# A change to a kernel

A Trainium2 kernel in Tile. Each change is traced through the code before it is run; then its result is given, and at the end why.

## The inputs

From the reference program:

~~~python
D_MODEL = 2048
BATCH = 1
SEQ = 256
DEPTH = 1
CHUNK = 64
Q_BLOCK = 128
N_MEM = 256
EPS = 1e-6
D_FF = 5504
MLA_HEADS = 8
QK_NOPE = 128
QK_ROPE = 64
V_HEAD = 128
Q_LORA = 512
KV_LORA = 256
ROPE_THETA = 10000.0
RWKV_HEADS = 16
RWKV_HEAD = 64
RWKV_WIDTH = RWKV_HEADS * RWKV_HEAD
DECAY_LORA = 64
A_LORA = 64
GATE_LORA = 128
LNX_EPS = 64e-5
MEM_HEADS = 4
MEM_HEAD = 256
N_BRANCH = 2
MLA_COLS = Q_LORA + KV_LORA + QK_ROPE
RWKV_COLS = 3 * RWKV_WIDTH + DECAY_LORA + A_LORA + GATE_LORA
GATE_COLS = N_BRANCH * D_MODEL
IN_COLS = MLA_COLS + RWKV_COLS + GATE_COLS
kernel_name = 'hybrid_mla_rwkv7_gated_macaron_layer'
~~~

The reference program's inputs, by name, type and shape:

~~~text
x: float32 [1, 256, 2048]
mem: float32 [1, 256, 2048]
positions: int32 [1, 256]
n_ffn1_pre: float32 [1, 2048]
n_ffn1_post: float32 [1, 2048]
w_ffn1_gate: float32 [1, 2048, 5504]
w_ffn1_up: float32 [1, 2048, 5504]
w_ffn1_down: float32 [1, 5504, 2048]
n_mix_pre: float32 [1, 2048]
n_mix_post: float32 [1, 2048]
w_in: float32 [1, 2048, 8256]
b_gate: float32 [1, 4096]
n_q_lat: float32 [1, 512]
w_uq: float32 [1, 512, 1536]
n_kv_lat: float32 [1, 256]
w_ukv: float32 [1, 256, 2048]
w_oa: float32 [1, 1024, 2048]
mu_shift: float32 [1, 3328]
w0: float32 [1, 1024]
w_w2: float32 [1, 64, 1024]
a0: float32 [1, 1024]
w_a2: float32 [1, 64, 1024]
w_g2: float32 [1, 128, 1024]
k_k: float32 [1, 1024]
k_a: float32 [1, 1024]
r_k: float32 [1, 16, 64]
lnx_w: float32 [1, 1024]
lnx_b: float32 [1, 1024]
w_ob: float32 [1, 1024, 2048]
w_o: float32 [1, 2048, 2048]
n_x_pre: float32 [1, 2048]
n_x_post: float32 [1, 2048]
n_mem: float32 [1, 2048]
w_cq: float32 [1, 2048, 1024]
w_ckv: float32 [1, 2048, 2048]
w_co: float32 [1, 1024, 2048]
n_ffn2_pre: float32 [1, 2048]
n_ffn2_post: float32 [1, 2048]
w_ffn2_gate: float32 [1, 2048, 5504]
w_ffn2_up: float32 [1, 2048, 5504]
w_ffn2_down: float32 [1, 5504, 2048]
~~~

## The kernel

This version passes the check below. Parts that the changes do not touch are left out, as marked.

~~~python
import math
from contextlib import ExitStack, contextmanager
import numpy as np
import concourse.bass as bass
import concourse.tile as tile
from concourse import mybir
from concourse.masks import make_identity
from concourse._compat import with_exitstack
F32 = mybir.dt.float32
F32R = mybir.dt.float32r
I32 = mybir.dt.int32
AF = mybir.ActivationFunctionType
ALU = mybir.AluOpType
AX = mybir.AxisListType
PSUM = bass.MemoryType.PSUM
P = 128
D = 2048
T = 256
NT = T // P
KD = D // P
DFF = 5504
KF = DFF // P
EPS = 1e-6
WT = 1024
RING = 3
SLOT = WT + 128
STILL = (64, 32)
SKEW = 4
SPIN = 7
BEFORE = 6
LEAD = 100
FIRST = 1000000
TOK_US, CH_US = 0.65, 0.33
SPAIRS = range(2, 10)
WIDE, EARLY = 34, 36
def _wide_order():
    rest = [k for k in range(WIDE) if k // 2 not in SPAIRS]
    out, rest = rest[:3], rest[3:]
    for i in SPAIRS:
        out.append((2 * i, 2 * i + 1))
        out, rest = out + rest[:2], rest[2:]
    assert not rest
    return out
COLS = {}
def _col_layout():
    off = 0
    for name, n in (
        ("n_ffn1_pre", 16), ("n_mix_pre", 16), ("n_x_pre", 16), ("n_mem", 16), ("n_ffn2_pre", 16),
        ("n_q_lat", 4), ("n_kv_lat", 2), ("mu_r", 8), ("mu_k", 8), ("mu_wa", 1), ("mu_g", 1),
        ("w0", 8), ("a0", 8), ("k_k", 8), ("k_a", 8), ("r_k", 8),
    ):
        COLS[name] = (off, n)
        off += n
    return off
NCOL = _col_layout()
CHUNK = 32
NC = T // CHUNK
GP = 4
HEADS_G = 2 * GP
PAIRS = 2 * GP
LNX_EPS = 64e-5
KAPPA = math.exp(-0.5)
TWO_PI_PARTS = (6.28125, 1.93500518798828125e-3, 2.0 * math.pi - 6.28125 - 1.93500518798828125e-3)
ROUND_MAGIC = 1.5 * 2.0 ** 23
CST = {"gram": 128, "sel": GP * HEADS_G}
NCST = sum(CST.values())
def _constants():
    out = {}
# ... lines 69 to 75 stand in the diff
    m[:64, 192:] = -1.0e30
    inv = 10000.0 ** (-np.arange(32) / 32.0)
    return np.concatenate([out[n] for n in CST], axis=1), m, np.tile(inv.astype(np.float32), (P, 1))
class Halves:
    def __init__(self, pool, name):
        self.pool, self.name, self.tiles = pool, name, {}
    def __call__(self, t, s):
        i, o = divmod(s.start, 1024)
        if i not in self.tiles:
            self.tiles[i] = self.pool.tile([P, NT, 1024], F32, tag="yh", name=self.name, bufs=2)
        return self.tiles[i][:, t, o : o + s.stop - s.start]
class Quarters:
    def __init__(self, tiles, a=None):
        self.tiles, self.a = tiles, a
    def __getitem__(self, i):
        p, k, *rest = i
        if k == slice(None):
            return Quarters(self.tiles, rest[0])
        if self.a is not None:
            rest = [self.a] + rest
        if isinstance(k, slice):
            q, o = divmod(k.start, 4)
            return self.tiles[q][(p, slice(o, o + k.stop - k.start), *rest)]
        return self.tiles[k // 4][(p, k % 4, *rest)]
def quarters(pool, name="hT"):
    return Quarters([pool.tile([P, 4, 2, T], F32R, tag="hT", name=name, bufs=4) for _ in range(4)])
class Passage:
    def __init__(self, L, gain, spill=None, keep=None):
        self.L, self.gain, self.spill = L, gain, spill if keep is None else keep
        self.wide = spill is not None
        self.h = quarters(L.hpool)
        flat = [x.rearrange("p k a t -> p (k a t)") for x in self.h.tiles[2:]]
        at = lambda i: flat[i // 2][:, i % 2 * WT : (i % 2 + 1) * WT]
        self.slots = [(at(0), at(1)), (at(2), at(3))]
        self.ss = [L.stat.tile([P, 4], F32, tag="ss", name="ss") for _ in range(NT)]
        self.r, self.late = [], []
        self.row = L.lazy_row(lambda: self.r)
        self.parts = self.steps()
    def enter(self):
        self.manual = self.L.tc.manual_schedule(engines={mybir.EngineType.PE})
        self.manual.__enter__()
    def go(self, n):
        for _ in range(n):
            next(self.parts)
    def end(self):
        for _ in self.parts:
            pass
        self.manual.__exit__(None, None, None)
    def transposes(self, t, c, out):
        L = self.L
        s = slice(c * 512, (c + 1) * 512)
        self.moved = self.update(t, s)
        if c > 1:
            L.after(self.moved, self.tiled)
        for j in range(4):
            L.nc.tensor.transpose(out(j), L.X[:, t, (c * 4 + j) * P : (c * 4 + j + 1) * P], L.ident)
        if self.spill is not None:
            L.nc.sync.dma_start(out=self.spill[t * P : (t + 1) * P, s], in_=L.X[:, t, s])
    def squares(self, c, prev):
        L = self.L
        for t in range(NT):
            L.after(L.sumsq(L.X[:, t, c * 512 : (c + 1) * 512], self.ss[t][:, c : c + 1]), prev)
    def tile(self, t, c):
        L = self.L
        ts = slice(t * P, (t + 1) * P)
        pool, tag = (L.pst, "tr") if (c == 0 if self.wide else t == 0) else (L.pss, "sm")
        pts = [pool.tile([P, 2, P], F32, tag=tag, name="tr") for _ in range(2)]
        self.transposes(t, c, lambda j: pts[j % 2][:, j // 2, :])
        for j in range(4):
            k = 4 * c + j
            self.cast, self.tiled = L.split(
                pts[j % 2][:, j // 2, :], self.h[:, k, 0, ts], self.h[:, k, 1, ts], L.col(self.gain, k))
    def both(self, c):
        L = self.L
        pts = [L.pst.tile([P, 2, T], F32, tag="tr", name="tr") for _ in range(2)]
        for t in range(NT):
            self.transposes(t, c, lambda j: pts[j % 2][:, j // 2, t * P : (t + 1) * P])
        for j in range(4):
            k = 4 * c + j
            self.last, L.last_lo = L.split(
                pts[j % 2][:, j // 2, :], self.h[:, k, 0, :], self.h[:, k, 1, :], L.col(self.gain, k))
    def steps(self):
        L = self.L
# ... lines 159 to 184 left out
class Layer:
# ... lines 186 to 228 left out
    def c(self, name, rows=P):
        o = 0
        for n, w in CST.items():
            if n == name:
                return self.cst[:rows, o : o + w]
# ... lines 234 to 253 left out
        at = {0: first, 1: second}
# ... lines 255 to 271 left out
        same = ins.ins.engine == prev.ins.engine
# ... lines 273 to 275 left out
    def weights(self, w, nk, c0, n, feed=None, still=False, parts=False, at=None):
        nc = self.nc
        kt = WT // n
        for k in at[0] if at else range(0, nk, kt):
# ... lines 280 to 290 left out
            for j, stop in zip(cuts, cuts[1:]):
# ... lines 292 to 294 left out
                e = slice(j * n, (j + step) * n)
# ... lines 296 to 323 left out
    def lin_ch_steps(self, w, nk, c0, n, x, evac, feed=None, before=0, parts=False, spare=False):
# ... lines 325 to 329 left out
        def one(t, k, hi, lo):
            ts = slice(t * P, (t + 1) * P)
            for j in range(nt):
                s = slice(j * P, (j + 1) * P)
# ... lines 334 to 336 left out
        for k, hi, lo in self.weights(w, nk, c0, n, feed, True, parts):
            if k < before:
                held.append((k, hi, lo))
                one(0, k, hi, lo)
                yield k
                if k == before - 1:
# ... lines 343 to 346 left out
            for j in range(nt):
                s = slice(j * P, (j + 1) * P)
# ... lines 349 to 356 left out
        for j in range(nt):
            y = self.tmp.tile([P, T], F32, tag="half", name="half", bufs=2)
# ... lines 359 to 366 left out
    def lin_tok_steps(self, w, nk, c0, n, xh, xl, evac, skew=0, passage=None, before=0, ps=None, at=None):
# ... lines 368 to 383 left out
        for k, hi, lo in self.weights(w, nk, c0, n, at=at):
            if k < before:
                held.append((k, hi, lo))
                step(0, *held[-1])
                yield k
                if k == before - 1:
# ... lines 390 to 394 left out
            if k >= nk - skew:
                if passage is not None and not held:
                    passage.enter()
                held.append((k, hi, lo))
# ... lines 399 to 436 left out
    def lin_wide(self, w, b, mh, ml, sums, ring, raws, banks, done):
# ... lines 438 to 441 left out
        def cut(raw):
# ... lines 443 to 445 left out
            before = self.last_cast, self.last_split
# ... lines 447 to 449 left out
            for ins, prev in zip((self.last_cast, self.last_split), before):
                self.after(ins, prev)
            return [(self.paired(hi[:, i : i + 512]), self.paired(lo[:, i : i + 512])) for i in range(0, n, 512)]
        def product(bank, x, wt, stop=False):
# ... lines 454 to 466 left out
        at = lambda k, t: tuple(x[:, k, t * P : (t + 1) * P] for x in (mh, ml))
# ... lines 468 to 501 left out
        self.after(nc.scalar.copy(out=u, in_=p1), self.last_cast)
# ... lines 503 to 509 left out
    def rstd(self, ss, n, half=False, weight=1.0):
        nc = self.nc
        f = 4.0 if half else 1.0
# ... lines 513 to 516 left out
        if m > 1:
            nc.vector.tensor_reduce(out=tot, in_=ss[:, : m - 1], axis=AX.X, op=ALU.add)
# ... lines 519 to 524 left out
    def row(self, r):
# ... lines 526 to 530 left out
        out = self.stat.tile([P, T], F32, tag="row", name="row", bufs=2)
        nc.scalar.copy(out=out, in_=ps)
        return out
    def lazy_row(self, r):
        made = []
        def get():
            if not made:
                made.append(self.row(r() if callable(r) else r))
# ... lines 539 to 552 left out
    def transposed(self, src, hi, lo, gain, t, k0):
# ... lines 554 to 558 left out
        s = slice(t * P, (t + 1) * P)
# ... lines 560 to 567 left out
    def pre_norm(self, gain, update):
# ... lines 569 to 572 left out
        for c in range(4):
            s = slice(c * 512, (c + 1) * 512)
# ... lines 575 to 588 left out
    def pre_norm_input(self, srcT, gain, pool, squares, order=False):
# ... lines 590 to 597 left out
        def feed(k0, m):
# ... lines 599 to 610 left out
            if k0 + m == g + 4:
                pending.append(lambda x=self.xraw: square(g, x))
# ... lines 613 to 630 left out
    def post_norm(self, lin, post, half, gain=None, spill=None, keep=None):
# ... lines 632 to 634 left out
        before = self.last_split
# ... lines 636 to 643 left out
        for c in range(4):
# ... lines 645 to 648 left out
            s = slice(c * 512, (c + 1) * 512)
            self.after(nc.sync.dma_start(out=g, in_=post[:, s].partition_broadcast(P)), before)
            def evac(t, ps):
# ... lines 652 to 654 left out
                if c == 3:
                    r[t] = self.rstd(ss[t], D, half)
                gained = lambda: nc.vector.tensor_mul(y(t, s), ps, g)
                if passage is not None and passage.wide and t == 1:
                    passage.late.append(gained)
                elif passage is None and c == 3 and t == 1:
                    late.append(gained)
# ... lines 662 to 665 left out
    def ffn(self, normed, wg, wu, wd, post, residual, *after):
        nc = self.nc
        passage = normed if isinstance(normed, Passage) else None
        h, row, *feed = (passage.h, passage.row) if passage else normed
        with self.tc.tile_pool(name="hid", bufs=1) as hid:
# ... lines 671 to 681 left out
            def evacs(c0):
                gate = {}
                def ev_gate(j, ps):
                    sg = hid.tile([P, T], F32, tag="sg", name="sg", bufs=2)
                    nc.vector.tensor_mul(sg, ps, row())
                    nc.scalar.activation(out=sg, in_=sg, func=AF.Silu)
                    nc.vector.tensor_mul(sg, sg, row())
# ... lines 689 to 699 left out
            for c0 in range(0, DFF, 256):
                n = min(256, DFF - c0)
                ev_gate, ev_up = evacs(c0)
                if c0 == 0 and passage is not None:
                    both = (self.lin_ch_steps(wg, KD, c0, n, h, ev_gate, before=4),
                            self.lin_ch_steps(wu, KD, c0, n, h, ev_up, before=4))
# ... lines 706 to 743 left out
            def refill():
                i = fresh.pop()
                t, s = i // 2, slice(i % 2 * 1024, (i % 2 + 1) * 1024)
# ... lines 747 to 780 left out
    def rope_tables(self, tp):
# ... lines 782 to 785 left out
        self.after(nc.scalar.dma_start(out=self.inv, in_=self.a["inv"]), self.last_split)
        nc.scalar.dma_start(out=pi, in_=self.a["positions"])
        pf = tp.tile([P, NT], F32, name="pf")
        self.after(nc.vector.tensor_copy(out=pf, in_=pi), self.last_lo)
# ... lines 790 to 792 left out
        for out, turn, shift in ((self.sin, 0.0, 0.0), (self.cos, 0.25, math.pi / 2)):
# ... lines 794 to 807 left out
            for half in range(2):
                nc.scalar.activation(
                    out=out[:, :, half, :], in_=r, func=AF.Sin, scale=-1.0 if half and out is self.sin else 1.0)
# ... lines 811 to 819 left out
    def latent_norm(self, pool, ps, r, n, hi, lo, gain, t):
# ... lines 821 to 828 left out
        self.later.append(lambda: self.transposed(cn[:, :n], hi, lo, gain, t, 0))
    def softmax(self, pool, sc, scale):
# ... lines 831 to 834 left out
        nc.vector.tensor_reduce(out=mx, in_=sc, axis=AX.X, op=ALU.max)
# ... lines 836 to 841 left out
    def mla_latents(self, mp, pool, normed):
# ... lines 843 to 852 left out
        steps = self.lin_tok_steps(
            w_in, KD, 0, 512, h[:, :, 0], h[:, :, 1],
            lambda t, ps: self.latent_norm(mp, ps, r, 512, self.cqh, self.cql, "n_q_lat", t), before=BEFORE)
# ... lines 856 to 862 left out
        def ev(t, ps):
# ... lines 864 to 868 left out
            def turn():
                pt = self.pst.tile([P, P], F32, tag="tr", name="tr")
                nc.tensor.transpose(pt, kr.rearrange("p a b -> p (a b)"), self.ident)
                for j in range(2):
                    q = slice(j * 64, j * 64 + 64)
                    nc.scalar.copy(out=self.krT[q, j, t * P : (t + 1) * P], in_=pt[q])
            self.later.append(turn)
# ... lines 876 to 885 left out
    def mla_heads(self, pool):
# ... lines 887 to 891 left out
        for c in range(4):
            psk = [self.psm.tile([P, T], F32, tag="mm", name="mm") for _ in range(2)]
            psv = [self.psm.tile([P, T], F32, tag="mm", name="mm") for _ in range(2)]
            for k, hi, lo in self.weights(a["w_ukv"], 2, c * 512, 512):
# ... lines 896 to 899 left out
                for j in range(2):
                    s = slice(j * 256, j * 256 + P)
# ... lines 902 to 905 left out
                for t in range(NT):
                    s = slice(t * P, (t + 1) * P)
# ... lines 908 to 919 left out
        for c in range(4):
            def ev(t, ps):
# ... lines 922 to 926 left out
                def turn(c=c):
# ... lines 928 to 931 left out
                    s = slice(t * P, (t + 1) * P)
                    nc.scalar.copy(out=self.qnT[:, 2 * c : 2 * c + 2, s], in_=pt[:, :2, :])
                    nc.vector.tensor_copy(out=self.qrT[:, c, s], in_=pt[:, 2, :])
                turns.append(turn)
# ... lines 936 to 941 left out
    def mla_attend(self, pool):
# ... lines 943 to 948 left out
        def scores(h):
            ps = []
            for qb in range(NT):
                n = (qb + 1) * P
                s = slice(qb * P, (qb + 1) * P)
# ... lines 954 to 956 left out
                ps.append(sc)
            out = []
            for qb, x in enumerate(ps):
# ... lines 960 to 962 left out
                out.append(self.softmax(pool, sc[:, :n], scale))
# ... lines 964 to 972 left out
        def values(h, pT):
            po = self.pss.tile([P, T], F32, tag="sm", name="po")
            vs = slice(h * P, (h + 1) * P)
            nc.tensor.matmul(po, self.mv[:, 0, vs], pT[:, :2, :].rearrange("p a b -> p (a b)"), start=True, stop=False)
            nc.tensor.matmul(po[:, P:], self.mv[:, 1, vs], pT[:, 2, :], start=False, stop=True)
            self.split(po, self.oTh[:, h, :], self.oTl[:, h, :])
# ... lines 979 to 1007 left out
    def shifted(self, pool, out, ps, row, mu, omu):
        nc = self.nc
        x = pool.tile([P, 512], F32, tag="hn", name="sh", bufs=2)[:, :T]
        nc.vector.tensor_mul(x, ps, row())
# ... lines 1012 to 1014 left out
    def rw_proj_rk_steps(self, pool, normed, g, k=None, between=()):
        h, row = normed.h, normed.row
# ... lines 1017 to 1020 left out
        for dst, base, nm in ((k, 1856, "k"), (r, 832, "r")):
            if dst is r:
                yield from between
            for sl in range(2):
                def ev(j, ps):
                    p = 2 * sl + j
                    self.shifted(pool, dst[:, p, :], ps, row, self.col("mu_" + nm, g * GP + p), self.col2("omu_" + nm, g * GP + p))
# ... lines 1028 to 1030 left out
    def rw_proj_lora_steps(self, pool, normed):
        h, row = normed.h, normed.row
# ... lines 1033 to 1035 left out
        def ev(j, ps):
            dst, nm = self.sg, ("wa", "g")[j]
            self.shifted(pool, dst, ps, row, self.col("mu_" + nm, 0), self.col2("omu_" + nm, 0))
# ... lines 1039 to 1049 left out
    def rw_proj_v(self, mp, pool, normed):
# ... lines 1051 to 1059 left out
        for c in range(2):
            s = slice(c * 512, (c + 1) * 512)
            mu = self.gp.tile([P, 512], F32, tag="g", name="g")
            nc.sync.dma_start(out=mu, in_=self.a["mu_v"][:, s].partition_broadcast(P))
            def ev(t, ps):
# ... lines 1065 to 1074 left out
                self.later.append(shift)
# ... lines 1076 to 1084 left out
    def rw_prep(self, pool, g, bon, ready):
# ... lines 1086 to 1089 left out
        cs = slice(g * 512, (g + 1) * 512)
# ... lines 1091 to 1094 left out
        for p2 in range(GP // 2):
            pl = (self.pss.tile([P, 2, T], F32, tag="sm", name="lora"), self.pst.tile([P, 2, T], F32, tag="tr", name="lora"))
            for j in range(2):
                p = 2 * p2 + j
                for x in range(2):
                    q = slice(x * 64, (x + 1) * 64)
# ... lines 1101 to 1175 left out
                    nc.tensor.matmul(
                        pb, rk[:, p, t * P : (t + 1) * P], sel[:, p, :], start=(p == 0), stop=(p == GP - 1))
            for h in range(2):
                o = (h ^ g) * PAIRS + GP * g
                nc.vector.tensor_copy(out=bon[:, t, o : o + GP], in_=pb[:, h * GP : (h + 1) * GP])
        e1 = pool.tile([P, GP, NC, CHUNK + 1], F32, tag="e1", name="e1")
        e2 = p4("e2")
        v4 = lambda x: x.rearrange("q p (c s) -> q p c s", s=CHUNK)
        nc.gpsimd.memset(e1[:, :, :, 0:1], 1.0)
        nc.scalar.activation(out=e1[:, :, :, 1:], in_=v4(lw), func=AF.Exp)
        nc.scalar.activation(out=e2, in_=lw, func=AF.Exp, scale=-1.0)
        arv = self.ar[:, g].rearrange("q c p (x s) -> q p c x s", x=2)
        bkv = self.bk[:, g].rearrange("q c p (x s) -> q p c x s", x=2)
        for out, x, y in (
            (bkv[:, :, :, g, :], v4(ta), v4(e2)), (bkv[:, :, :, 1 - g, :], v4(k), v4(e2)),
            (arv[:, :, :, g, :], v4(kk), e1[:, :, :, 0:CHUNK]), (arv[:, :, :, 1 - g, :], v4(r), e1[:, :, :, 1:]),
        ):
            behind(nc.vector.tensor_mul(out, x, y))
            yield 2.6
        nc.vector.tensor_copy(
            out=self.wc[:, :, g * GP : (g + 1) * GP].rearrange("q c p -> q p c"), in_=e1[:, :, :, CHUNK])
    def half(self, i):
        return slice(64 * i, 64 * i + 64)
    def role(self, i, x, g):
        o = 64 * i + 32 * (x ^ g)
        return slice(o, o + 32)
    def rw_gram(self, G):
        nc = self.nc
        masks = self.c("gram").rearrange("p (g x) -> p g x", g=2)
        tiles = lambda pool, tag, name: [
            pool.tile([P, 2, GP, 64], F32, tag=tag, name=name) for g in range(2)]
        units = [(e, p, g, h) for e in range(2) for p in range(GP) for g in range(2) for h in range(2)]
        for cc in range(NC // 2):
            ps, pt = tiles(self.pss, "sm", "gr"), tiles(self.pst, "tr", "bt")
            for e, p, g, h in units:
                q = self.half(h)
                nc.tensor.matmul(
                    ps[g][self.half(h ^ g), e, p, :], self.bk[q, g, 2 * cc + e, p, :],
                    self.ar[q, g, 2 * cc + e, p, :], start=True, stop=True)
            for e, p, g, h in units:
                q = self.half(h)
                nc.tensor.matmul(
                    pt[g][self.half(h ^ g), e, p, :], self.bk[q, g, 2 * cc + e, p, :], self.ident[q, q],
                    start=True, stop=True)
            for g in range(2):
                nc.vector.tensor_mul(
                    G[:, g, cc].rearrange("p e j x -> p (e j) x"), ps[g].rearrange("p e j x -> p (e j) x"),
                    masks[:, g : g + 1].broadcast_to([P, 2 * GP, 64]))
                nc.scalar.copy(out=self.bk[:, g, 2 * cc : 2 * cc + 2], in_=pt[g])
            yield 2.6
    def rw_inverse(self, pool, G):
        nc = self.nc
        C = CHUNK
        nb = 64
        LT = pool.tile([2 * nb, C, C], F32, tag="p4", name="LT", bufs=6)
        TT = pool.tile([2 * nb, C, C], F32, tag="p4", name="TT", bufs=6)
        tm = pool.tile([2 * nb, C, C], F32, tag="p4", name="tm", bufs=6)
        ld = self.dram.tile([2, 2, NC // 2, 2 * GP, C, C], F32, name="ld")
        td = self.dram.tile([2, 2, NC // 2, 2 * GP, C, C], F32, name="td")
        def moves(where):
            for cc in range(0, NC // 2, 2):
                for q in range(2):
                    for g in range(2):
                        yield (where[q, g, cc : cc + 2].rearrange("c b s t -> s (c b) t"),
                               G[self.role(q, 0, g), g, cc : cc + 2].rearrange("p c e j x -> p (c e j) x")
                               [:, :, self.role(0, 0, g)])
        for there, here in moves(ld):
            nc.gpsimd.dma_start(out=there, in_=here)
        nc.gpsimd.dma_start(out=LT, in_=ld.rearrange("q g c b s t -> (q g c b) s t"))
        nc.vector.memset(TT, 0.0)
        nc.vector.memset(TT.rearrange("b s t -> b (s t)")[:, :: C + 1], 1.0)
        for s in range(C - 1):
            n = C - 1 - s
            sh = [2 * nb, s + 1, n]
            nc.vector.tensor_mul(
                tm[:, : s + 1, :n], TT[:, : s + 1, s : s + 1].broadcast_to(sh),
                LT[:, s : s + 1, s + 1 :].broadcast_to(sh))
            nc.vector.tensor_add(TT[:, : s + 1, s + 1 :], TT[:, : s + 1, s + 1 :], tm[:, : s + 1, :n])
        nc.gpsimd.dma_start(out=td.rearrange("q g c b s t -> (q g c b) s t"), in_=TT)
        for there, here in moves(td):
# ... lines 1256 to 1261 stand in the diff
                load = self.nc.gpsimd.dma_start(
                    out=uv[self.role(i, 1, g), GP * g : GP * g + GP].rearrange("s p v -> s (p v)"),
                    in_=self.vsh[c * CHUNK : (c + 1) * CHUNK, o : o + 256])
                if c < 3:
                    self.after(load, self.small)
        return uv
    def rw_chain(self, pool, G):
        nc = self.nc
        units = [(j, g, h) for j in range(GP) for g in range(2) for h in range(2)]
        block = lambda rows, c, j, g, cols: G[rows, g, c // 2, c % 2, j, cols]
        role, half = self.role, self.half
        ones = lambda g: slice(GP * g, GP * g + GP)
        both = lambda where, tag, name: [where.tile([P, GP, 64], F32, tag=tag, name=name) for g in range(2)]
        S2 = pool.tile([P, 2, PAIRS, 64], F32, tag="e1", name="S")
        S = None
        self.last_o = []
        copies = (nc.scalar.copy, nc.vector.tensor_copy)
# ... lines 1279 to 1285 stand in the diff
            return po
        uvs = [self.rw_values(pool, c) for c in range(2)]
        po = from_values(0, uvs[0])
        yield 64.0
        for c in range(NC):
            uv = uvs[c]
            if c + 2 < NC:
                uvs.append(self.rw_values(pool, c + 2))
            if S is not None:
                for j, g, h in units:
                    rows = half(h)
                    nc.tensor.matmul(
                        po[g][half(h ^ g), j, :], self.ar[rows, g, c, j, :], S[rows, GP * g + j, :], start=False,
                        stop=(j == GP - 1))
            rhs = pool.tile([P, PAIRS, 64], F32, tag="ww", name="rhs", bufs=2)
            for g, copy in enumerate(copies):
                copy(out=rhs[:, ones(g)], in_=po[g])
            if c:
                yield 1.9
            pu = self.pst.tile([P, PAIRS, 64], F32, tag="tr", name="pu")
            for j, g, h in units:
                rows = role(h ^ g, 0, g)
                nc.tensor.matmul(
                    pu[rows, GP * g + j, :], block(rows, c, j, g, role(0, 0, g)), rhs[rows, GP * g + j, :],
                    start=True, stop=True)
            for g, copy in enumerate(copies):
                for i in range(2):
                    rows = role(i, 0, g)
                    solved = copy(out=uv[rows, ones(g)], in_=pu[rows, ones(g)])
                    if c == 0:
                        self.after(solved, (self.last_cast, self.last_split)[g])
            if c == NC - 1:
                self.last_S = solved
            yield 2.2
            if c < NC - 1:
                pn = both(self.pst, "tr", "pn")
                for j, g, h in units:
                    rows = half(h ^ g)
                    nc.tensor.matmul(
                        pn[g][half(h), j, :], self.bk[rows, g, c, j, :], uv[rows, GP * g + j, :],
                        start=True, stop=True)
                Sn = S2[:, c % 2]
                w = self.wc[:, c].unsqueeze(2).broadcast_to([P, PAIRS, 64])
                if S is None:
                    for g in range(2):
                        nc.vector.tensor_mul(Sn[:, ones(g)], pn[g], w[:, ones(g)])
                else:
                    for g in range(2):
# ... lines 1334 to 1342 stand in the diff
                nc.scalar.copy(out=o[:, ones(g)], in_=po[g])
            for g in range(2):
                for i in range(2):
                    a = i * 512 + g * 256
                    last = nc.gpsimd.dma_start(
                        out=self.osc[c * CHUNK : (c + 1) * CHUNK, a : a + 256],
                        in_=o[role(i, 1, g), ones(g)].rearrange("q p v -> q (p v)"))
            self.last_o.append(last)
            if c < NC - 1:
                S = Sn
                yield 1.4
                po = from_values(c + 1, uvs[c + 1])
    def rw_scale(self, pool, t, h, bon, behind):
        nc, a = self.nc, self.a
        cs = slice(h * 512, (h + 1) * 512)
        ts = slice(t * P, (t + 1) * P)
        H = HEADS_G
        rows = pool.tile([P, 2, 512], F32, tag="p4", name="lnx", bufs=6)
        for j, n in enumerate(("lnx_w", "lnx_b")):
            self.after(nc.gpsimd.dma_start(out=rows[:, j, :], in_=a[n][:, cs].partition_broadcast(P)), behind)
        ab = pool.tile([P, 2, 512], F32, tag="p4", name="ab", bufs=6)
        self.after(nc.gpsimd.dma_start(out=ab[:, 1, :], in_=self.vsh[ts, cs]), behind)
        def arithmetic():
            v = ab[:, 1, :].rearrange("p (h v) -> p h v", v=64)
            scaled = nc.vector.tensor_mul(
                v, v, bon[:, t, h * H : (h + 1) * H].unsqueeze(2).broadcast_to([P, H, 64]))
            self.after(scaled, self.last_S)
            if t:
                self.after(scaled, self.last_split)
            nc.vector.tensor_add(ab[:, 1, :], ab[:, 1, :], rows[:, 1, :])
            yield ab
            pg = self.psm.tile([P, 512], F32, tag="mm", name="pg")
            nc.tensor.matmul(pg, self.sg[:, ts], self.wg2[:, cs], start=True, stop=True)
            self.after(nc.vector.tensor_mul(ab[:, 0, :], rows[:, 0, :], pg), self.last_S if t == 0 else self.last_split)
            nc.vector.tensor_mul(ab[:, 1, :], ab[:, 1, :], pg)
            yield ab
        return arithmetic()
    def rw_group_norm(self, pool, t, ab):
        nc = self.nc
        H = HEADS_G
        ovs = []
        for h in range(2):
            ov = pool.tile([P, 2, 512], F32, tag="p4", name="ov", bufs=6)
            nc.gpsimd.dma_start(out=ov[:, 0, :], in_=self.osc[t * P : (t + 1) * P, h * 512 : (h + 1) * 512])
            ovs.append(ov)
        heads = lambda ov, j: ov[:, j, :].rearrange("p (h v) -> p h v", v=64)
        bc = lambda x: x.unsqueeze(2).broadcast_to([P, H, 64])
        yield
        var, self.normed = [], []
        for ov in ovs:
            behind = self.last_S if t == 0 else self.last_split
            o, sq = heads(ov, 0), heads(ov, 1)
            mean = self.stat.tile([P, H], F32, tag="gm", name="gm")
            var.append(self.stat.tile([P, H], F32, tag="gv", name="gv"))
            self.after(nc.vector.tensor_reduce(out=mean, in_=o, axis=AX.X, op=ALU.add), behind)
            nc.vector.tensor_scalar_mul(mean, mean, 1.0 / 64)
            nc.vector.tensor_sub(o, o, bc(mean))
            self.after(nc.scalar.activation(out=sq, in_=o, func=AF.Square), self.last_cast)
            if t:
                yield
            self.after(nc.vector.tensor_reduce(out=var[-1], in_=sq, axis=AX.X, op=ALU.add), behind if t == 0 else self.last_split)
            nc.vector.tensor_scalar(
                out=var[-1], in0=var[-1], scalar1=1.0 / 64, scalar2=LNX_EPS, op0=ALU.mult, op1=ALU.add)
            nc.gpsimd.tensor_tensor(out=var[-1], in0=var[-1], in1=self.mhalf.broadcast_to([P, H]), op=ALU.pow)
            yield
        for h, ov in enumerate(ovs):
            behind = self.last_S if t == 0 else self.last_split
            o = heads(ov, 0)
            self.after(nc.vector.tensor_mul(o, o, bc(var[h])), behind)
            nc.vector.tensor_mul(ov[:, 0, :], ov[:, 0, :], ab[t, h][:, 0, :])
            nc.vector.tensor_add(ov[:, 0, :], ov[:, 0, :], ab[t, h][:, 1, :])
            self.normed.append(ov[:, 0, :])
            yield
    def gate_steps(self, pool, normed, c, use):
        nc = self.nc
        h, r = normed.h, normed.r
        b = self.gp.tile([P, 512], F32, tag="g", name="g")
        nc.sync.dma_start(out=b, in_=self.a["b_gate"][:, c * 512 : (c + 1) * 512].partition_broadcast(P))
        def ev(t, ps):
            x = pool.tile([P, 512], F32, tag="hn", name="gt", bufs=2)
# ... lines 1423 to 1430 left out
    def out_a_steps(self, ya, blocks=range(4)):
        for c in blocks:
            s = slice(c * 512, (c + 1) * 512)
# ... lines 1434 to 1437 left out
    def mix(self, normed, xsp):
# ... lines 1439 to 1441 left out
        with tc.tile_pool(name="mixp", bufs=1) as mp:
# ... lines 1443 to 1455 left out
            with tc.tile_pool(name="rwkv", bufs=1) as pool:
# ... lines 1457 to 1461 left out
                def z_tiles(where, *tags):
                    for x, tag in zip((zh, zl), tags):
                        x.append(where.tile([P, 8, P], F32R, tag=tag, name="z"))
                def fill():
# ... lines 1466 to 1470 left out
                    for c in range(8):
                        s = slice(c % 4 * 512, (c % 4 + 1) * 512)
# ... lines 1473 to 1478 left out
                def rwkv():
# ... lines 1480 to 1483 left out
                    G = self.hpool.tile([P, 2, NC // 2, 2, GP, 64], F32, tag="big", bufs=1, name="G")
# ... lines 1485 to 1543 left out
                for c in range(4):
                    s = slice(c * 512, (c + 1) * 512)
                    def ev(t, ps):
# ... lines 1547 to 1553 left out
                        self.merged.append(lambda c=c: self.transposed(m, mh, ml, None, t, 4 * c))
                    with tc.manual_schedule(engines={mybir.EngineType.PE}):
                        for i, _ in enumerate(
                                self.lin_tok_steps(a["w_ob"], 8, c * 512, 512, zh, zl, ev, before=4 * (c == 0))):
# ... lines 1558 to 1579 left out
    def xattn(self, m, xsp):
        nc, a, tc = self.nc, self.a, self.tc
        with tc.tile_pool(name="xat", bufs=1) as pool:
# ... lines 1583 to 1603 left out
            hq, _, row = self.pre_norm("n_x_pre", update)
            tc.cur_priority = after
            o = pool.tile([P, 2, 8, T], F32R, tag="oT", name="oT")
            def query(h):
                q = pool.tile([P, 2, T], F32, tag="q", name="q", bufs=4)
                self.lin_ch(a["w_cq"], KD, h * 256, 256, hq,
                            lambda j, ps: nc.vector.tensor_mul(q[:, j, :], ps, row()))
                return q
            def attend(h, q):
# ... lines 1613 to 1623 left out
                for j in range(2):
                    po = self.pss.tile([P, T], F32, tag="sm", name="xo")
                    for m in range(NT):
                        vs = slice(h * 256 + j * P, h * 256 + (j + 1) * P)
                        nc.tensor.matmul(po, v[:, m, vs], pT[:, m, :], start=(m == 0), stop=(m == NT - 1))
                    self.split(po, o[:, 0, 2 * h + j, :], o[:, 1, 2 * h + j, :])
            qs = [query(0), query(1)]
            attend(0, qs[0])
            qs.append(query(2))
            attend(1, qs[1])
            qs.append(query(3))
# ... lines 1635 to 1641 left out
    def store(self, update):
        for t in range(NT):
            for c in range(4):
                s = slice(c * 512, (c + 1) * 512)
# ... lines 1646 to 1648 left out
def layer(ctx: ExitStack, tc, a):
    L = Layer(ctx, tc, a)
    squares = [L.hpool.tile([P, KD // 2, T], F32, tag="yh", bufs=2, name="squares") for _ in range(2)]
    h, feed = L.pre_norm_input(a["xT"], "n_ffn1_pre", L.hpool, squares, True)
    stats, row = L.square_stats(squares)
    normed = (h, row, feed, stats)
# ... lines 1655 to 1669 left out
def _tiles(w, cuts, moving):
# ... lines 1671 to 1673 left out
    for i, n in enumerate(cuts):
        kt = WT // n
        order = np.arange(n).reshape(-1, 2).T.reshape(-1) if moving(i, n) else np.arange(n)
        for k in range(0, nk, kt):
            out.append(w[k * P : (k + kt) * P, c0 + order].reshape(-1, P, n).transpose(1, 0, 2).reshape(-1))
        c0 += n
    assert c0 == w.shape[1]
    return np.concatenate(out)
def _wide_tiles(w):
    out, order = [], np.arange(512).reshape(-1, 2).T.reshape(-1)
    ks = [k for item in _wide_order() for k in (item if isinstance(item, tuple) else (item,))]
    for c0 in range(0, D, WT):
        for k in ks:
            out.append(w[k * P : (k + 1) * P, c0 + np.concatenate([order, 512 + order])].reshape(-1))
        for h in range(2):
            for k in range(WIDE, KF, 2):
                x = w[k * P : (k + 2) * P, c0 + h * 512 + order]
                out.append(x.reshape(-1, P, 512).transpose(1, 0, 2).reshape(-1))
    return np.concatenate(out)
def _layout(inputs):
    f = lambda n: np.ascontiguousarray(np.asarray(inputs[n]))
# ... lines 1695 to 1702 left out
    heads = np.arange(1024).reshape(2, GP, 2, 64).transpose(2, 0, 1, 3)
    heads = np.stack([heads[:, 0], heads[::-1, 1]], axis=1).reshape(-1)
    arr["w_in"] = np.concatenate([arr["w_in"][:, :2880], arr["w_in"][:, 2880 + heads], arr["w_in"][:, 3904:]], axis=1)
# ... lines 1706 to 1714 left out
    for n in COLS:
        v = {"mu_r": mu[:1024], "mu_k": mu[1024:2048], "mu_wa": mu[3072:3200], "mu_g": mu[3200:3328]}.get(n)
        v = f(n)[0].reshape(-1) if v is None else v
        cols.append(v.reshape(-1, P).T)
    arr["cols"] = np.concatenate(cols, axis=1)
    arr["cst"], arr["mask"], arr["inv"] = _constants()
    return {n: np.ascontiguousarray(v) for n, v in arr.items()}
# ... lines 1722 to 1735 left out
~~~

## The check

Each version is built for the chip and then run in the instruction-level simulator with its race detector on. The run must end, and the outputs must be finite and agree with the reference within bounds. A version can fail by a data race, a semaphore race, a deadlock, NaN or inf, wrong values, a read of memory that it has not written, or a refusal by the build. The simulator fills memory that was never written with NaN and refuses most reads of bytes that still belong to an earlier tile. Tile gives a tile its slot at its first write; tiles of one tag take their slots in the order in which the code first writes them, while other ready work may be reordered; a deadlock over slots is found when the kernel is built.

## Change 1, to the kernel above

~~~diff
--- before.py
+++ after.py
@@ -69,7 +69,11 @@
     row = np.arange(P)
     b, a = row % 32, np.arange(64)
     before = np.where(a[None, :] < 32, b[:, None] < a[None, :] % 32, b[:, None] <= a[None, :] % 32)
-    out["gram"] = np.concatenate([before, np.roll(before, 32, axis=1)], axis=1).astype(np.float32)
+    grams = []
+    for g in range(2):
+        value = (row // 32 % 2 != g)[:, None] & (a[None, :] >= 32)
+        grams.append(np.roll(np.where(value, 0.5, 1.0) * before, 32 * g, axis=1))
+    out["gram"] = np.concatenate(grams, axis=1).astype(np.float32)
     head = np.arange(GP)[None, :, None] + GP * (row[:, None, None] // 64)
     out["sel"] = (head == np.arange(HEADS_G)[None, None, :]).astype(np.float32).reshape(P, -1)
     m = np.zeros((P, 256), np.float32)
@@ -1256,6 +1260,8 @@
             nc.gpsimd.dma_start(out=here, in_=there)
     def rw_values(self, pool, c):
         uv = pool.tile([P, PAIRS, 64], F32, tag="uv", name="uv", bufs=3)
+        if c:
+            self.nc.gpsimd.memset(uv, 0.0)
         for g in range(2):
             for i in range(2):
                 o = i * 512 + g * 256
@@ -1279,7 +1285,7 @@
         def from_values(c, uv):
             po = both(self.pss, "sm", "po")
             for j, g, h in units:
-                rows = role(h ^ g, 1, g)
+                rows = half(h ^ g) if c else role(h ^ g, 1, g)
                 nc.tensor.matmul(
                     po[g][half(h ^ g), j, :], block(rows, c, j, g, slice(0, 64)), uv[rows, GP * g + j, :],
                     start=(j == 0), stop=(c == 0 and j == GP - 1))
@@ -1334,9 +1340,9 @@
                         nc.vector.tensor_add(Sn[:, ones(g)], S[:, ones(g)], pn[g])
                     self.last_S = nc.vector.tensor_mul(Sn, Sn, w)
             for j, g, h in units:
-                rows = role(h ^ g, 0, g)
+                rows = half(h ^ g)
                 nc.tensor.matmul(
-                    po[g][role(h ^ g, 1, g), j, :], block(rows, c, j, g, role(0, 1, g)), uv[rows, GP * g + j, :],
+                    po[g][rows, j, :], block(rows, c, j, g, slice(0, 64)), uv[rows, GP * g + j, :],
                     start=False, stop=(j == GP - 1), skip_group_check=True)
             o = pool.tile([P, PAIRS, 64], F32, tag="o", name="o", bufs=1)
             for g in range(2):
~~~

### Trace

1. The diff, hunk by hunk.
- Hunk 1, `_constants`: `out["gram"]` stays [128, 128]; some entries become 0.5.
- Hunk 2, `rw_values`: a GpSimd `memset(uv, 0.0)` for c ≥ 1, tag "uv", `bufs=3`, shape [128, 8, 64].
- Hunk 3, `from_values`: for c ≥ 1 the contraction runs over 64 rows `half(h ^ g)` of `G` and `uv`; the output in `po` (pool `pss`, tag "sm") is as before.
- Hunk 4, the last matmuls of a chunk: contraction over 64 rows, 64 columns of `G`, output on 64 partitions of `po[g]`.

2. Layout. Let i = h ^ g. `role(i, x, g)` starts at 64i + 32(x ^ g). `rw_prep` puts `ta` and `kk` at x = g, `k` and `r` at x = 1 − g. So within a half, role 0 rows of `G` are b rows and role 1 rows are k rows; role 0 columns are a columns and role 1 columns are r columns. Call the four blocks Gba, Gbr, Gka, Gkr. `rw_inverse` reads Gba and overwrites it through `moves(td)` with T = (I − L)^−1, unit diagonal. In `uv`, role 1 rows hold V by DMA, role 0 rows hold U after `solved = copy(...)`.

3. Hunk 1. For g = 0, `value` is true for rows 32..63 and 96..127 and columns 32..63: role 1 rows and r columns. For g = 1 it is true for rows 0..31 and 64..95, which `role(i, 1, 1)` gives; the roll by 32 moves the columns to 0..31, `role(0, 1, 1)`. In both groups only Gkr is halved. Gba, which `rw_inverse` reads, keeps its strict mask, and `NCST` is the same.

4. What must arrive in `o`. The store reads `o[role(i, 1, g), ones(g)]`, the r rows only. The old sum there is Gkr^T V (from `from_values`) + r·S + Gbr^T U (last matmul). In the new code `from_values` gives 0.5 Gkr^T V. The last matmul gives Gbr^T U + 0.5 Gkr^T V, since `uv` role 1 rows still hold V: the `solved` copies write only `role(i, 0, g)`. The total equals the old one, and halving is exact in fp32.

5. Does hunk 4 spoil the a rows? They now receive T^T U + Gka^T V on top. `rhs` was copied from `po[g]` earlier in the chunk, by `copy(out=rhs[:, ones(g)], in_=po[g])`; Tile orders the later matmul write after that read. The a rows go into `o` but no DMA takes them. All terms are finite, so the extra sum is dead data.

6. Hunk 3 for c ≥ 1. The added rows are role 0: lhsT is [T, Gbr], rhs is `uv` role 0 rows. At that time U is not solved, so the rows have to be zero. `uvs[1]` comes from `rw_values(pool, 1)` with its memset; `uvs[2..7]` are made at c = 0..5, each with a memset of all 128 partitions. `from_values(c + 1, uvs[c + 1])` comes before chunk c + 1's `solved` copies, which Tile holds behind this read. Finite × 0 = 0. The T block is written by `moves(td)`, or by `rw_gram` before it; both are tracked writes of `G`. For c = 0 the rows stay `role(i, 1, g)`, so the unwritten role 0 rows of `uvs[0]` are not read there. Hunk 4 at c = 0 reads them after four `solved` copies cover both i and both g.

7. The memset and its neighbours. It becomes the first write of `uv`; slots run 0, 1, 2, 0, 1, 2, 0, 1 for c = 0..7. The memset for c = 3 needs slot 0, released after chunk 0's last readers of `uvs[0]`, the `pn` and hunk 4 matmuls. Those depend on PE, ScalarE and VectorE and on `uvs[0]` loads only. The following loads are DMAs into the same tile, write after write, which Tile orders by semaphore. Previously the loads took the slot at the same place on the same queue. One shift: memsets for c = 1, 2 lack `self.after(load, self.small)`; three slots serve three tiles, and the tag has no other printed user, so no cycle forms. Memset to SBUF on GpSimd is a legal operand.

8. Accumulation bits. Each `po[g]` is [128, 4, 64] fp32, 1 KiB, padded to one bank. `from_values` sets `start` at j = 0 for each h, on 64 partitions, two quadrants, disjoint between the two h. Later j find clear bits and overwrite. All 64 partitions and 256 columns then have bits set, so hunk 4's `start=False` on 64 partitions adds. `skip_group_check=True` is kept on that matmul; the flags of `from_values` are the same lines as before.

9. Row tiles in one bank. The Trainium skill, "PSUM — Partial Sum Buffer", states that TensorE writes from different row tiles of one tiling mode into one bank × quadrant collide. Per output half i of `po[g]`, old order: `from_values` from the 32 rows role(i, 1, g); the S matmuls from `half(h)` = half(i ^ g); the last from role(i, 0, g). New order: half(i), half(i ^ g), half(i), for c ≥ 1.
- For g = 0 all three use one row tile.
- For g = 1, `from_values` writes half i from rows half(i), and the S matmuls write it from half(1 − i). Between `from_values(c + 1)` and the S matmuls of c + 1 no PE instruction is printed; they wait on `Sn`, which does not depend on `from_values`. In the old code these were tiles of 32 and 64 rows, two tiling modes; now both are 64×64 tiles.

10. Following that suspicion. `units` runs j, g, h. The last four `from_values` matmuls at j = 3 are (g, h) = (0,0), (0,1), (1,0), (1,1), with rows half 0, 1, 1, 0. The S matmuls begin (0,0) rows half 0, (0,1) rows half 1, then (1,0): rows half 0, output `po[1][half 1]`. The earlier write of `po[1][half 1]` came from rows half 1, four instructions back; it is followed on row half 1 by S (0,1), and between them row half 0 runs two matmuls. `po[1][half 0]` is last written from rows half 0 and next from rows half 1 by S (1,1), again four instructions later. No printed wait separates these pairs: same bank, same quadrants, same tiling mode, different row tiles, queue order only. `self.after` between same-engine instructions is left out and is not applied here. The Trainium skill, "TensorE: Matmul & The Clock Gate", gives matmuls completing in order but running concurrently across row groups, so completion order does not exclude overlap. The explicit care in the kernel, one PSUM tile per g, keeps such pairs apart elsewhere.

11. S matmuls to hunk 4 for g = 1 also change row tile, but the `rhs` copy reads `po` after the former and `solved` precedes the latter, so semaphores separate them. At c = 0 the same chain separates `from_values` from hunk 4.

12. Weighing. The arithmetic, zeros, slots and bits close. The open item is step 10: `po[1]` written from half(i) and then half(1 − i) in one tiling mode with no wait, first at c = 1. The old change of tile size between these groups is gone. The forecast is a PSUM bank conflict between two TensorE row tiles, reported as a race; if the detector accepts the pair, the version should pass.

Verdict before the run: it fails with a data race (chance of passing: 42 in 100).

### Result

The version failed with a data race.

~~~text
PsumBankConflict: PSUM bank conflict (core 0): PE WRITE(po_9983) and the earlier PE WRITE(po_9983) both use PSUM bank 6, partitions 64-95, and nothing orders them: the earlier instruction is PE instruction #6066 and engine PE is only synchronized with PE instructions through #6042. PSUM collision: two Tensor Engine matmuls from different row tiles (stationary operands at SBUF partitions 64 and 0, tiling mode 64x64) write the same PSUM bank quadrant (partitions 64-127 and 64-127) without ordering. The PE array runs different row tiles of one tiling mode concurrently; on trn2 this is NRT error 1004 (PSUM_COLLISION) at 4 or more fp32 columns per matmul and silently wrong sums at 1-2 columns.
Prior Instruction I-9998 :  PE Matmult out=[dt.float32@po_9983_set+16576:[[256, 64], [1, 64]]] in=[dt.float32@uv_9415_set+33216:[[512, 64], [1, 64]], dt.float32@G_8957_set+264640:[[4096, 64], [1, 64]]] start_tensor_calc=False stop_tensor_calc=False tile_size=(64, 64) tile_position=(64, 64) 
Current Instruction I-10008 :  PE Matmult wait:S[DVE_49]>=1280 out=[dt.float32@po_9983_set+16384:[[256, 64], [1, 64]]] in=[dt.float32@S_9409_set+256:[[1024, 64], [1, 64]], dt.float32@ar_7984_set+2304:[[4096, 64], [1, 64]]] start_tensor_calc=False stop_tensor_calc=False tile_size=(64, 64) tile_position=(0, 64) 
~~~

## Trying a fix

Step 10 found it: I-9998 (`uv`, j = 3, row tile 64) and I-10008 (`S`, j = 0, row tile 0) write `po[1]`, bank 6. PE #6066 lies beyond the synchronized #6042. Group 1 needs its former 32-row tile in `from_values`; group 0, with one row tile, stays widened.

~~~diff
--- before.py
+++ after.py
@@ -1286,5 +1286,5 @@
             po = both(self.pss, "sm", "po")
             for j, g, h in units:
-                rows = half(h ^ g) if c else role(h ^ g, 1, g)
+                rows = half(h ^ g) if c and g == 0 else role(h ^ g, 1, g)
                 nc.tensor.matmul(
                     po[g][half(h ^ g), j, :], block(rows, c, j, g, slice(0, 64)), uv[rows, GP * g + j, :],
~~~

Group 1 again goes from a 32-row tile to the 64-row `S` tile, a pair the passing kernel had, and group 0 keeps one row tile throughout. The sum still holds: role 1 rows give half of the V term, and the widened last matmul gives the rest. That matmul changes row tile after `S` for group 1, but the `rhs` copy and the `pu` matmuls order it. A fault in later chunks could still be hidden. Chance of passing: 88 in 100.

The patched version passed the check.

The pass confirms the repair in the simulator; the patched version was not run on a chip. The same-mode pair is gone, so the patch cures the fault; group 1 gives up the widened `from_values`. "group 0 keeps one row tile throughout" is false: at c = 0 `from_values` still uses 32 rows. Group 1's columns of the memset could be dropped: its role 0 rows are read only after `solved`.

## Why change 1 failed

The rule comes from the message and from the Trainium skill, "PSUM — Partial Sum Buffer": TensorE writes from different row tiles of one tiling mode into one bank × quadrant can collide when nothing orders them, even at disjoint columns. Before the change, 32-row tiles in `from_values` kept the modes apart, without a wait; that cross-mode pair passed in the simulator only. A chip would be harmed whenever the two writes overlap: 64 columns ≥ 4 gives error 1004.

The trace in hindsight. Steps 9 and 10 decided it. Step 10 named the reported pair, and its counts (four back, two on half 0) hold in code order.

Step 7 is false in "depend on PE, ScalarE and VectorE and on `uvs[0]` loads only": those matmuls also depend on `G`, written by the GpSimd DMAs of `moves(td)`. Its no-cycle claim rested partly on left-out lines; the build settles it.

The result settles step 12's doubt about the detector. The patched version keeps the halved mask and the widened last matmul, so steps 3 to 5 hold in the simulator. It runs step 6's zeroed rows to the end for group 0 only.

To carry over. When a change alters a matmul's contraction rows, list for each PSUM bank × quadrant the successive writers with their tile size and start partition. Two writers that now share a tiling mode but differ in row tile need a wait or an explicit drain between them, or separate PSUM tiles. The patch instead gives group 1's two writers different tiling modes again, with no wait between them; that is shown here in the simulator only.
